# A change to a kernel

A Trainium2 kernel in raw Bass. Each change is traced through the code before it is run; then its result is given, and at the end why.

## The inputs

From the reference program:

~~~python
D_MODEL = 1024
BATCH = 1
SEQ = 256
DEPTH = 1
SSD_INNER = 2 * D_MODEL
SSD_HEAD_DIM = 64
SSD_HEADS = SSD_INNER // SSD_HEAD_DIM
SSD_GROUPS = 8
SSD_HEADS_PER_GROUP = SSD_HEADS // SSD_GROUPS
SSD_STATE = 128
SSD_CONV = 4
SSD_CHUNK = 128
SSD_CONV_DIM = SSD_INNER + 2 * SSD_GROUPS * SSD_STATE
SC_WIDTH = D_MODEL
SC_KERNEL = 3
N_EXPERTS = 64
TOP_K = 8
N_EXPERT_GROUPS = 8
TOPK_EXPERT_GROUPS = 4
D_EXPERT = 256
ROUTED_SCALE = 2.5
MOE_BLOCK = 128
LN_EPS = 1e-5
RMS_EPS = 1e-5
ALPHA = (2.0 * DEPTH) ** 0.25
BETA = (8.0 * DEPTH) ** -0.25
_IN_SIZES = (SSD_INNER, SSD_CONV_DIM, SSD_HEADS, SC_WIDTH, SC_WIDTH, SC_WIDTH, D_MODEL, D_MODEL)
IN_COLS = int(sum(_IN_SIZES))
IN_SPLITS = [int(v) for v in np.cumsum(_IN_SIZES)[:-1]]
DEPTH_2 = 2
HEAD_DIM = 64
FOX_HEADS = 8
FOX_WIDTH = FOX_HEADS * HEAD_DIM
POOL_GROUPS = 4
POOL_WINDOWS = (2, 4, 8, 16)
POOL_WIDTH = D_MODEL - FOX_WIDTH
POOL_GROUP_DIM = POOL_WIDTH // POOL_GROUPS
Q_BLOCK = 128
DECAY_LORA = 64
def setup_inputs(seed=0):
    out = dict(first_inputs(seed))
    for name, value in second_inputs(seed + 1).items():
        if name != "x":
            out[name + "_2"] = value
    return out
def setup_inputs(seed=0):
    import zlib
    import numpy as np
    out = dict(_drawn_inputs(seed))
    spreads = {}
    factors = {'ssd_conv_b': 8.0,
     'ssd_D': 7.569,
     'ssd_norm_w': 2.861,
     'hy_q_gain_2': 4.024,
     'hy_k_gain_2': 4.089,
     'rw_k_k_2': 6.462,
     'rw_ln_b_2': 6.932}
    for name, (base, spread) in spreads.items():
        noise = np.random.default_rng([zlib.crc32(name.encode()), seed]).standard_normal(out[name].shape)
        drawn = base * np.exp(spread * noise) if base else spread * noise
        out[name] = __import__('jax').numpy.asarray(drawn.astype(out[name].dtype))
    for name, factor in factors.items():
        out[name] = (out[name] * factor).astype(out[name].dtype)
    return out
~~~

## The kernel

This version passes the check below. Parts that the changes do not touch are left out, as marked.

~~~python
from contextlib import ExitStack
import concourse.bass as bass
from concourse import mybir
F32 = mybir.dt.float32
F32R = mybir.dt.float32r
ALU = mybir.AluOpType
ACT = mybir.ActivationFunctionType
AX_X = mybir.AxisListType.X
P = 128
T = 256
NT = T // P
D = 1024
KC = D // P
# ... lines 14 to 16 left out
HPG = HEADS // GROUPS
HD = 64
# ... lines 19 to 29 left out
CH = 64
# ... lines 31 to 35 left out
SLOTS = 6
TW = 2048
BANKS = 8
R_BUFS = (4, 14)
TILE_STAGES = [("ada1", 12), ("z", 8), ("xbc", 16), ("sc", 12), ("gates", 8), ("ssd_out", 8), ("sc_out", 4),
# ... lines 41 to 50 left out
def starts(stages):
    at, out = 0, {}
# ... lines 53 to 61 left out
TILES = starts(TILE_STAGES)
UNITS = starts(UNIT_STAGES)
N_TILES = TILES["end"]
# ... lines 65 to 71 stand in the diff
N_CONST = CONST["end"]
SSDP = starts([("dt_w", KC * HEADS), ("conv_w", 32 * 4), ("conv_b", 32), ("sc_w", KC * 3), ("norm_w", 16)])
# ... lines 74 to 76 left out
def build(nc, a, out, dbg=None):
    with ExitStack() as ctx:
# ... lines 79 to 82 left out
        arena = ctx.enter_context(nc.sbuf_tensor("arena", [P, 16 * TW], F32))
        arena_r = nc.alloc_sbuf_tensor_at("arena_r", [P, (R_BUFS[1] - R_BUFS[0]) * TW], F32R,
                                          offset=arena_at + R_BUFS[0] * TW * 4)
        cst = ctx.enter_context(nc.sbuf_tensor("cst", [P, N_CONST], F32))
        small = ctx.enter_context(nc.sbuf_tensor("small", [P, 520], F32))
# ... lines 88 to 94 stand in the diff
            if name not in sems:
                sems[name] = ctx.enter_context(nc.semaphore(name))
            return sems[name]
        def buf(i, n=1):
            return arena[:, i * TW:(i + n) * TW]
        def rbuf(i, n=1):
            return arena_r[:, (i - R_BUFS[0]) * TW:(i - R_BUFS[0] + n) * TW]
        def tok(ap):
            return ap.rearrange("p (t n) -> p t n", t=NT)
        def feat(ap):
            return ap.rearrange("p (c t) -> p c t", t=T)
        def const(name, n=P):
            return cst[:, CONST[name]:CONST[name] + n]
        def heads(ap, w=HD):
            return ap.rearrange("p (h d) -> p h d", d=w)
        def spread(ap, n):
            return ap.unsqueeze(2).to_broadcast([ap.shape[0], ap.shape[1], n])
        def rows(ap, n):
            return ap.unsqueeze(1).to_broadcast([ap.shape[0], n, ap.shape[1]])
        small_at = starts([("c", 8), ("st", 24), ("mv", 4), ("ms", 2), ("sq", 32), ("rs", 32), ("dt", 64), ("dA", 64),
                           ("dec", 64), ("G", 2 * (EXPERTS + 1)), ("p2", 84), ("one", 1)])
        def sml(name, n, off=0):
            at = small_at[name] + off
            return small[:, at:at + n]
# ... lines 119 to 124 left out
        def pb(stage, i):
            return ps[:, bank(stage, i), :]
# ... lines 127 to 131 left out
        def full(eng, stage, i):
            eng.wait_ge(sem(f"ps_full{bank(stage, i)}"), use(stage, i) + 1)
        def was_read(eng, stage, i):
            eng.wait_ge(sem(f"ps_read{bank(stage, i)}"), use(stage, i) + 1)
        def all_read(eng, stage, n):
            for i in range(max(0, n - BANKS), n):
                was_read(eng, stage, i)
        def units_in_bank(n, b):
            return (n - b + BANKS - 1) // BANKS
        def slot(stage, i):
            return (TILES[stage] + i) % SLOTS
        def loaded(pe, stage, i, rounds=0):
            pe.wait_ge(sem(f"w_loaded{slot(stage, i)}"), ((TILES[stage] + i) // SLOTS + 1 + rounds) * 16)
        def used(mm, stage, i):
            mm.then_inc(sem(f"w_used{slot(stage, i)}"), 1)
        def splits(stage, i, rounds=0):
# ... lines 148 to 162 left out
            def read(self, ins, stage, i):
                ins.then_inc(sem(f"ps_read{bank(stage, i)}"), 1)
                self.eng.wait_ge(sem(f"ps_read{bank(stage, i)}"), use(stage, i) + 1)
        for s in range(SLOTS):
            sem(f"w_loaded{s}")
            sem(f"w_used{s}")
# ... lines 169 to 173 left out
        hT = feat(buf(4))
# ... lines 175 to 181 left out
        ga, gb = feat(buf(12)), feat(buf(13))
        b14, b15 = buf(14), buf(15)
# ... lines 184 to 187 left out
        y_q = buf(3, 2).rearrange("p (q n) -> p q n", n=HPG * HD)
# ... lines 189 to 206 left out
        hT_hi, hT_lo = feat(rbuf(4)), feat(rbuf(13))
# ... lines 208 to 223 left out
        variant = [feat(buf(6)), feat(buf(7))]
        variant_hi, variant_lo = [feat(rbuf(11)), feat(rbuf(12))], [feat(rbuf(6)), feat(rbuf(7))]
        shifted = feat(buf(5))
        lora1 = buf(0, 2)[:, 0:KC * 288].rearrange("p (k n) -> p k n", n=288)
# ... lines 228 to 234 stand in the diff
        art = buf(4, 2).rearrange("p (c r t) -> p c r t", r=2, t=T)
        bTf, kTf = feat(buf(11)), feat(buf(12))
        arb = buf(0, 2).rearrange("p (t h n) -> p t h n", t=NT, h=RW_H)
        u_rw, yv, aT = tok(buf(7)), tok(b14), feat(buf(8))
# ... lines 239 to 260 left out
        def _(sp):
            for s in range(SLOTS):
                sp.dma_start(ring[:, s, :], a["weights"][s]).then_inc(sem(f"w_loaded{s}"), 16)
            with sp.Fori(1, N_TILES // SLOTS) as r:
                for s in range(SLOTS):
                    sp.wait_ge(sem(f"w_used{s}"), r)
                    sp.dma_start(ring[:, s, :], a["weights"][r * SLOTS + s]).then_inc(sem(f"w_loaded{s}"), 16)
            for n in range(N_TILES // SLOTS * SLOTS, N_TILES):
                sp.wait_ge(sem(f"w_used{n % SLOTS}"), n // SLOTS)
                sp.dma_start(ring[:, n % SLOTS, :], a["weights"][n]).then_inc(sem(f"w_loaded{n % SLOTS}"), 16)
# ... lines 271 to 279 left out
        def _(pool):
            def row(dst, src):
                return pool.dma_start(dst, src.to_broadcast([P, src.shape[1]]))
            pool.dma_start(sml("c", 8), a["c"]).then_inc(sem("c_in"), 16)
            pool_step = Steps(pool, "pool_order")
            pool.dma_start(x, a["x"][0].rearrange("(t p) n -> p t n", p=P)).then_inc(sem("x_in"), 16)
            pool.dma_start(cst[:], a["consts"]).then_inc(sem("const_in"), 16)
            row(buf(5, 2)[:, 0:3 * D], a["b_ada"][:, 0:3 * D]).then_inc(sem("b_ada1_in"), 16)
            pool.dma_start(ssdp, a["ssd_params"]).then_inc(sem("ssdp_in"), 16)
            pool.dma_start(b15[:, 616:1128], a["router_w"]).then_inc(sem("router_in"), 16)
            row(rows1, a["rows1"]).then_inc(sem("rows1_in"), 16)
# ... lines 291 to 318 left out
            row(buf(7, 2)[:, 0:3 * D], a["b_ada"][:, 3 * D:6 * D]).then_inc(sem("b_ada2_in"), 16)
            row(buf(6), a["ln1"]).then_inc(sem("ln1_in"), 16)
            pool.wait_ge(sem("x1_ready"), 1)
            row(buf(6), a["ln2"]).then_inc(sem("ln2_in"), 16)
            pool.wait_ge(sem("x2_ready"), 1)
            pool.dma_start(sml("p2", 84), a["p2_params"]).then_inc(sem("p2_in"), 16)
            pool.dma_start(b15[:, 0:64], a["f_w"]).then_inc(sem("f_w_in"), 16)
            row(b15[:, 64:200], a["rows2"]).then_inc(sem("rows2_in"), 16)
            pool.dma_start(b15[:, 256:768], a["pool_w"]).then_inc(sem("pool_w_in"), 16)
            pool.dma_start(b14, a["bands"]).then_inc(sem("bands_in"), 16)
            all_read(pool, "hy_out", 4)
            pool.dma_start(buf(0, 2)[:, 0:KC * 288], a["lora1"]).then_inc(sem("lora1_in"), 16)
# ... lines 331 to 343 stand in the diff
            def carry(mm):
# ... lines 345 to 349 left out
            def split(stage, i, rounds=0):
                pe.wait_ge(sem(f"w_split{slot(stage, i)}"), splits(stage, i, rounds))
            def three(dst, lhs, stage, tile, cols, start, stop):
                hi, lo = lhs
                w, rest = hi_of(stage, tile)[:, cols], ring_lo[:, slot(stage, tile), cols]
# ... lines 355 to 364 stand in the diff
                            head, mm = three(pb(stage, unit + t), [part[:, k, tokens(t)] for part in lhs], stage,
                                             tile + half, slice((k % 4) * 512, (k % 4 + 1) * 512),
                                             k == 0, k == KC - 1)
                            if k == 4 * half and t == 0:
                                carry(head)
                        if half:
                            filled(mm, stage, unit + t)
                    if not half:
                        used(mm, stage, tile)
                used_late(stage, tile + 1)
# ... lines 375 to 393 left out
            def turn(stage, unit, blocks):
                claim(pe, stage, unit)
                for n, src in enumerate(blocks):
                    mm = pe.transpose(pb(stage, unit)[0:src.shape[1], n * P:n * P + src.shape[0]], src, ident)
                    if n == 0 and len(blocks) > 1:
                        carry(mm)
                filled(mm, stage, unit)
            def turn_all(stage, src, chunks):
                for i in range(chunks // 2):
                    turn(stage, i, [src[:, t, (2 * i + c) * P:(2 * i + c + 1) * P] for c in range(2) for t in range(NT)])
# ... lines 404 to 447 left out
                def step(e, j, rounds=0, first=False, second=False):
                    warm = not first or before > 0
                    gate_up(e, j, rounds, 0, warm)
                    if not first:
                        turn_hidden(e - 1, 1, warm)
                        down(e - 1, down_tile(j - 1), rounds, 0, second, False)
                    gate_up(e, j, rounds, 1, warm)
                    turn_hidden(e, 0, warm)
                    if not first:
                        down(e - 1, down_tile(j - 1), rounds, 1, second, False)
# ... lines 458 to 486 left out
            modulation("ada1")
# ... lines 488 to 494 stand in the diff
            for t in range(NT):
# ... lines 496 to 523 left out
            for q in range(16):
# ... lines 525 to 540 left out
                else:
# ... lines 542 to 549 stand in the diff
                loaded(pe, "ssd_out", j)
# ... lines 551 to 556 left out
            pe.wait_ge(sem("lo_w_o"), 8)
# ... lines 558 to 629 left out
            experts("ffn0")
            pe.wait_ge(sem("acc_read"), 8)
# ... lines 632 to 646 stand in the diff
            was_read(pe, "lw", 0)
            was_read(pe, "la", 0)
# ... lines 649 to 660 left out
            pe.wait_ge(sem("logw"), 1)
# ... lines 662 to 665 left out
            for p in range(8):
                for t in range(NT):
# ... lines 668 to 677 stand in the diff
            all_read(pe, "kT", 4)
            def inverses(pair):
                both = (2 * pair, 2 * pair + 1)
                def unit(n, k):
# ... lines 682 to 691 left out
                for n in both:
                    t, p, tk = n // 8, n % 8, tokens(n // 8)
                    for j in range(2):
                        at = slice(HD * j, HD * j + HD)
                        i, dst = unit(n, j)
                        filled(pe.matmul(dst[:, 0:P], art[at, p, 0, tk], bTf[at, p, tk], start=True, stop=True), "inv", i)
                    for j in range(2):
                        at = slice(HD * j, HD * j + HD)
# ... lines 700 to 742 left out
            for c in range(4):
                t, lo = c // 2, CH * (c % 2)
                rs, tk = slice(lo, lo + CH), slice(c * CH, (c + 1) * CH)
# ... lines 746 to 771 left out
                if c < 3:
                    for b in range(2):
                        claim(pe, "seq", u + b)
                        for p in range(4 * b, 4 * b + 4):
                            dst = pb("seq", u + b)[:, (p % 4) * P:(p % 4 + 1) * P]
                            pr = slice(p * P, (p + 1) * P)
                            pe.matmul(dst, b_hat[rs, t, pr], u_rw[rs, t, pr], start=True, stop=False)
# ... lines 779 to 786 stand in the diff
            pe.wait_ge(sem("f1_ready"), 1)
            turn_all("f1T", h_tok, KC)
# ... lines 789 to 791 left out
        def _(act):
# ... lines 793 to 795 left out
            def copy_units(stage, n, dst, func=ACT.Copy):
                for i in range(n):
                    full(act, stage, i)
                    step.read(fn(dst(i), pb(stage, i), func), stage, i)
# ... lines 800 to 806 left out
            def round_tile(stage, i, rounds=0):
                loaded(act, stage, i, rounds)
                s = slot(stage, i)
                if stage not in EXPERTS_OF and i >= 3:
                    act.wait_ge(sem(f"w_used{slot(stage, i - 3)}"), (TILES[stage] + i - 3) // SLOTS + 1)
                fn(hi_of(stage, i), ring[:, s, :], ACT.Copy).then_inc(sem(f"w_hi{s}"), 1)
            def round_ahead(stage, u, n):
# ... lines 814 to 822 stand in the diff
                        fn(rbuf(4)[:, i * 512:(i + 1) * 512], pb(stage, i), ACT.Copy).then_inc(sem("hT_hi"), 1)
                    else:
                        for c in range(2):
                            fn(hT_hi[:, 2 * i + c, :], pb(stage, i)[:, c * T:(c + 1) * T], ACT.Copy,
                               scale=gain[:, 2 * i + c:2 * i + c + 1]).then_inc(sem("hT_hi"), 1)
            def root(n):
                roots[0] += 1
                act.wait_ge(sem("root_asked"), roots[0])
                step(fn(sml("rs", n), sml("sq", n), ACT.Sqrt), "root_done")
            def experts(stage):
# ... lines 833 to 836 left out
                def hidden(e, t, warm=True):
# ... lines 838 to 840 left out
                    fn(hidT_hi[:, t, :], ps[:, 6 + t, 0:T], ACT.Copy).then_inc(sem(f"hidT_hi{t}"), 1)
# ... lines 842 to 855 left out
                        one(i * 2 + j, j + 2, rounds=i - 1)
# ... lines 857 to 862 stand in the diff
            round_ahead("z", -1, 8)
            for i in range(4):
                full(act, "h1T", i)
                fn(rbuf(12)[:, i * 512:(i + 1) * 512], pb("h1T", i), ACT.Copy).then_inc(sem("hT_hi"), 1)
# ... lines 867 to 924 left out
            for j in range(8):
                act.wait_ge(sem("merged"), j + 1)
                fn(hT_hi[:, j, :], ga[:, j, :], ACT.Copy).then_inc(sem("hi_w_o"), 1)
# ... lines 928 to 933 stand in the diff
                step.read(fn(rt_scores[:, t, :], pb("router", t)[:, 0:EXPERTS], ACT.Sigmoid), "router", t)
            experts("moe")
            root(2)
# ... lines 937 to 942 stand in the diff
            step(fn(sml("dec", 16), sml("dA", 16), ACT.Ln, bias=1.0), "f_ln")
            hy = [q_tok, k_tok, v_tok, og, u_tok]
# ... lines 945 to 950 stand in the diff
            root(32)
            copy_units("qkT", 4, lambda i: buf(10)[:, i * 512:(i + 1) * 512])
# ... lines 953 to 964 left out
            for g in range(4):
                full(act, "pool", g)
                step.read(fn(pooledT[:, g, :], pb("pool", g)[:, 0:T], ACT.Copy), "pool", g)
            for g in range(4):
# ... lines 969 to 998 stand in the diff
            step.read(fn(lora_wa[64:128, :], pb("la", 0)[64:128, 0:T], ACT.Copy), "la", 0)
# ... lines 1000 to 1003 left out
            all_read(act, "w2", 4)
            step(fn(buf(11), buf(11), ACT.Sigmoid), "w_sigmoid")
# ... lines 1006 to 1012 stand in the diff
                act.wait_ge(sem("kk_done"), 1)
                act.wait_ge(sem("l_before"), i + 1)
                step(fn(p_cum[:, t, cols], pb("L", i), ACT.Exp))
                step.read(fn(p_inv[:, t, cols], pb("L", i), ACT.Exp, scale=-1.0), "L", i)
# ... lines 1017 to 1023 stand in the diff
                both = (2 * pair, 2 * pair + 1)
# ... lines 1025 to 1040 left out
                for n in both:
# ... lines 1042 to 1045 left out
                    u = inv_unit(n, 20)
# ... lines 1047 to 1054 stand in the diff
        @block.vector
        def _(dve):
            step = Steps(dve, "dve_order")
            ts, tt, stt = dve.tensor_scalar, dve.tensor_tensor, dve.scalar_tensor_tensor
            M, A, S = ALU.mult, ALU.add, ALU.subtract
            roots = [0]
            def inverse_root(n):
                roots[0] += 1
                dve.wait_ge(sem("root_done"), roots[0])
                step(dve.reciprocal(sml("rs", n), sml("rs", n)))
# ... lines 1065 to 1090 left out
            def rest_of_tile(stage, i, rounds=0):
                s = slot(stage, i)
                dve.wait_ge(sem(f"w_hi{s}"), splits(stage, i, rounds))
                tt(ring_lo[:, s, :], ring[:, s, :], hi_of(stage, i).bitcast(F32), S).then_inc(sem(f"w_split{s}"), 1)
            def rest_ahead(stage, u, n):
# ... lines 1096 to 1105 stand in the diff
                    dve.wait_ge(sem("hT_hi"), hT_hi_seen[0])
                    for c in range(chunks):
                        if gain is None:
                            at = slice(i * 512, (i + 1) * 512)
# ... lines 1110 to 1124 left out
            def experts(stage):
# ... lines 1126 to 1134 left out
                def hidden(e, t):
                    dve.wait_ge(sem(f"hidT_hi{t}"), before + e + 1)
                    tt(hidT_lo[:, t, :], ps[:, 6 + t, 0:T], hidT_hi[:, t, :].bitcast(F32), S).then_inc(sem(f"hidT{t}"), 1)
# ... lines 1138 to 1151 left out
                        one(i * 2 + j, j + 2, rounds=i - 1)
# ... lines 1153 to 1158 stand in the diff
            dve.wait_ge(sem("c_silu"), 1)
            step(dve.tensor_copy(c_cols, spread(sml("sq", 8), P)), "c_cols")
            dve.wait_ge(sem("x_in"), 16)
            layer_norm(h_tok, x)
            dve.wait_ge(sem("b_ada1_in"), 16)
# ... lines 1164 to 1173 stand in the diff
            dve.wait_ge(sem("rows1_in"), 16)
# ... lines 1175 to 1209 left out
            for q in range(16):
# ... lines 1211 to 1228 left out
                step(tt(y_q[:, q, :], y_q[:, q, :], zs[:, t, cols], M), "ssd_y")
# ... lines 1230 to 1248 stand in the diff
                full(dve, "w_o", i)
# ... lines 1250 to 1257 left out
            modulation("ada2", buf(7, 2), (mod_shift, mod_scale, mod_gate))
# ... lines 1259 to 1264 stand in the diff
            above, equal = rt[:, 272:336], rt[:, 336:400]
# ... lines 1266 to 1300 left out
            step(tt(x, x, rows(buf(6)[:, D:2 * D], NT), A), "x2_ready")
# ... lines 1302 to 1307 stand in the diff
            for t in range(NT):
# ... lines 1309 to 1314 left out
            for h in range(FOX_H):
                lf0, lf1 = lf[:, h:h + 1], lf[:, FOX_H + h:FOX_H + h + 1]
                step(ts(fgate[:, h, 0:P], gt, lf0, None, M), "fgate")
                step(ts(fgate[:, h, P:2 * P], ones, lf1, None, M), "fgate")
# ... lines 1319 to 1324 stand in the diff
            step(dve.tensor_reduce(sml("sq", 32), heads(buf(12)), AX_X, A))
# ... lines 1326 to 1339 left out
            for n in range(2 * FOX_H):
# ... lines 1341 to 1347 left out
                step(ts(sml("rs", 1, n), sml("ms", 1), -1.0, None, M), "att_max")
# ... lines 1349 to 1358 stand in the diff
                step.read(tt(x[:, t, cols], pb("hy_out", i), x[:, t, cols], A), "hy_out", i)
            rms_norm(h_tok, x, "f0_ready")
            hT_parts("f0T", p2("ffn_norm", 8))
            def ffn(stage):
                experts(stage)
                for i in range(4):
                    cols, t = slice(i % 2 * 512, i % 2 * 512 + 512), i // 2
# ... lines 1366 to 1372 stand in the diff
            before_use = {2: ("rw_r", 3), 3: ("rw_k", 3), 4: ("rw_v", 3), 5: ("lw", 0)}
            for n, m in enumerate((0, 2, 3, 1, 4, 5)):
                if n in before_use:
# ... lines 1376 to 1389 stand in the diff
                    cols, t = slice(i // 2 * 512, i // 2 * 512 + 512), i % 2
                    full(dve, stage, i)
                    step.read(tt(dst[:, t, cols], pb(stage, i), buf(3)[:, off + i // 2 * 512:off + i // 2 * 512 + 512], A),
# ... lines 1393 to 1429 stand in the diff
                for n in both:
# ... lines 1431 to 1455 left out
            for c in range(4):
                t, lo = c // 2, CH * (c % 2)
                rs = slice(lo, lo + CH)
# ... lines 1459 to 1468 left out
                if c < 3:
# ... lines 1470 to 1476 left out
                            step.read(dve.tensor_copy(new, ps_b), "seq", u + b)
# ... lines 1478 to 1485 stand in the diff
            step(tt(sq_h, y_h, y_h, M))
# ... lines 1487 to 1500 stand in the diff
                step.read(tt(x[:, t, cols], pb("rw_o", i), x[:, t, cols], A), "rw_o", i)
# ... lines 1502 to 1528 left out
def _weights(np, v):
    out = np.empty((N_TILES, P, TW), np.float32)
    at = [0]
# ... lines 1532 to 1541 left out
    def experts(each):
        waiting = None
        for g, u, d in each:
# ... lines 1545 to 1547 left out
            waiting = d.reshape(2, P, D).transpose(1, 0, 2).reshape(P, TW)
# ... lines 1549 to 1623 left out
~~~

## The check

Each version is built for the chip and then run in the instruction-level simulator with its race detector on. The run must end, and the outputs must be finite and agree with the reference within bounds. A version can fail by a data race, a semaphore race, a deadlock, NaN or inf, wrong values, a read of memory that it has not written, or a refusal by the build. The simulator fills memory that was never written with NaN and refuses most reads of bytes that still belong to an earlier tile.

## Change 1, to the kernel above

~~~diff
--- before.py
+++ after.py
@@ -65,7 +65,7 @@
 EXPERTS_BEFORE = {"moe": 0, "ffn0": EXPERTS + 1, "ffn1": EXPERTS + 1 + D_FF // F_E}
 EXPERTS_OF = {"moe": EXPERTS + 1, "ffn0": D_FF // F_E, "ffn1": D_FF // F_E}
 SPLIT = ("z", "w_o", "moe", "hy_in", "hy_out", "ffn0", "rw_r", "rw_k", "rw_v", "rw_o", "ffn1")
-FOLLOWS = {"a0T": "hy_in", "yoT": "rw_o", "h2T": "moe", "f0T": "ffn0", "f1T": "ffn1"}
+NEXT = {"moe": "hy_in", "ffn0": "rw_r"}
 CONST_COLS = [("ident", P), ("le", P), ("gt", P), ("ones", P), ("neg", P), ("low", P), ("rw", 2 * P),
               ("two", P), ("ind", 2), ("before", 64)]
 CONST = starts(CONST_COLS)
@@ -88,7 +88,9 @@
         twin_at = (nc.sbuf_base + 31) // 32 * 32
         twin = ctx.enter_context(nc.sbuf_tensor("twin", [P, TW + P], F32))
         twin_r = nc.alloc_sbuf_tensor_at("twin_r", [P, TW], F32R, offset=twin_at)
-        high = ctx.enter_context(nc.sbuf_tensor("high", [P, 2, TW], F32R))
+        spare_at = (nc.sbuf_base + 31) // 32 * 32
+        spare = ctx.enter_context(nc.sbuf_tensor("spare", [P, 2, TW], F32))
+        high = nc.alloc_sbuf_tensor_at("high", [P, 2, TW], F32R, offset=spare_at)
         ps = ctx.enter_context(nc.psum_tensor("ps", [P, BANKS, 512], F32))
         sems = {}
         def sem(name):
@@ -228,7 +230,8 @@
         lora2 = buf(1)[:, 512:512 + D]
         lora_wa, lora_g, lora_g2 = b14[:, 0:256], b14[:, 256:512], b14[0:32, 512:768]
         g2a, g2b = b14[:, D:2 * D], b15[0:32, D:2 * D]
-        logw, a_tok, g_tok, r_til, v_rw = tok(buf(11)), tok(buf(12)), tok(buf(13)), tok(buf(8)), tok(buf(10))
+        logw, a_tok, g_tok, r_til, v_rw = tok(buf(11)), tok(buf(12)), tok(spare[:, 0, :]), tok(buf(8)), tok(buf(10))
+        kk, rkk = tok(buf(13)), tok(spare[:, 1, :])
         a_til, b_hat, k_hat = tok(buf(6)), tok(buf(3)), tok(buf(9))
         r_tok = r_til
         p_cum, p_inv = tok(buf(4)), tok(buf(5))
@@ -331,13 +334,21 @@
             pool.dma_start(buf(1)[:, 512:512 + D], a["lora2"]).then_inc(sem("lora2_in"), 16)
             pool.dma_start(b14[:, D:2 * D], a["g2"][0:P, :]).then_inc(sem("g2_in"), 16)
             pool.dma_start(b15[0:32, D:2 * D], a["g2"][P:160, :]).then_inc(sem("g2_in"), 16)
+            row(b15[:, 0:D], a["rw_kk_ka"][:, 0:D]).then_inc(sem("kk_in"), 16)
             full(pool, "r0T", 3)
             row(buf(3), a["rw_w0a0"]).then_inc(sem("w0a0_in"), 16)
             full(pool, "lg", 1)
-            row(buf(6), a["rw_kk_ka"]).then_inc(sem("kkka_in"), 16)
+            row(buf(6)[:, 0:D], a["rw_kk_ka"][:, D:2 * D]).then_inc(sem("ka_in"), 16)
             row(buf(7)[:, 0:D], a["rw_rk"]).then_inc(sem("rk_in"), 16)
             full(pool, "inv", 16 * 21 - 1)
             row(buf(12), a["rw_ln"]).then_inc(sem("rw_ln_in"), 16)
+            pool.wait_ge(sem("rw_ln_in"), 16)
+            pool.wait_ge(sem("bonus"), 1)
+            all_read(pool, "g2", 4)
+            pool_step(pool.tensor_tensor(heads(buf(6)), heads(buf(10)), spread(sml("dec", 32), HD), ALU.mult))
+            pool_step(pool.tensor_tensor(tok(buf(6)), tok(buf(6)), rows(buf(12)[:, D:2 * D], NT), ALU.add))
+            pool_step(pool.tensor_tensor(tok(buf(6)), tok(buf(6)), g_tok, ALU.mult))
+            pool_step(pool.tensor_tensor(g_tok, g_tok, rows(buf(12)[:, 0:D], NT), ALU.mult), "y_parts")
         @block.tensor
         def _(pe):
             late = []
@@ -355,10 +366,12 @@
                 head = pe.matmul(dst, hi, w, start=start, stop=False, skip_group_check=True)
                 pe.matmul(dst, hi, rest, start=False, stop=False, skip_group_check=True)
                 return head, pe.matmul(dst, lo, w, start=False, stop=stop, skip_group_check=True)
-            def product_tok(stage, lhs, unit, tile):
+            def product_tok(stage, lhs, unit, tile, ready=None):
                 for t in range(NT):
                     claim(pe, stage, unit + t)
                 for half in range(2):
+                    if ready:
+                        ready(half)
                     split(stage, tile + half)
                     for t in range(NT):
                         for k in range(4 * half, 4 * half + 4):
@@ -488,7 +501,7 @@
             pe.wait_ge(sem("const_in"), 16)
             pe.wait_ge(sem("h1_ready"), 1)
             turn_all("h1T", h_tok, KC)
-            pe.wait_ge(sem("lo_h1T"), 1)
+            pe.wait_ge(sem("lo_h1T"), 4)
             for u in range(4):
                 product_tok("z", (h1_hi, hT_lo), 2 * u, 2 * u)
             pe.wait_ge(sem("ssdp_in"), 16)
@@ -542,8 +555,9 @@
                     was_read(pe, "ssd", 4 * g + 3)
                     small_product("ssd", 4 * q + 3, pb("ssd", 4 * q + 3)[:, 0:256],
                                   [(cF[:, g, tokens(1)], ssd_state[:, g, :])])
-            pe.wait_ge(sem("y_ready"), 1)
             for i in range(8):
+                if i % 4 == 0:
+                    pe.wait_ge(sem("y_ready"), i // 4 + 1)
                 turn("yT", i, [xs_tok[:, t, (2 * i + c) * P:(2 * i + c + 1) * P] for c in range(2) for t in range(NT)])
             all_read(pe, "yT", 8)
             for j in range(8):
@@ -632,15 +646,15 @@
             pe.wait_ge(sem("r0_ready"), 1)
             turn_all("r0T", h_tok, KC)
             for n, stage in enumerate(("rw_r", "rw_k", "rw_v")):
-                pe.wait_ge(sem("variant_lo"), n + 1)
                 for u in range(2):
-                    product_tok(stage, (variant_hi[n % 2], variant_lo[n % 2]), 2 * u, 2 * u)
+                    product_tok(stage, (variant_hi[n % 2], variant_lo[n % 2]), 2 * u, 2 * u,
+                                ready=lambda half: pe.wait_ge(sem("variant_lo"), 2 * n + half + 1))
             pe.wait_ge(sem("lora1_in"), 16)
-            pe.wait_ge(sem("variant"), 4)
+            pe.wait_ge(sem("variant"), 8)
             small_product("lw", 0, pb("lw", 0)[0:64, 0:T], [(lora1[:, k, 0:64], variant[1][:, k, :]) for k in range(KC)])
-            pe.wait_ge(sem("variant"), 5)
+            pe.wait_ge(sem("variant"), 10)
             small_product("la", 0, pb("la", 0)[64:128, 0:T], [(lora1[:, k, 64:128], variant[0][:, k, :]) for k in range(KC)])
-            pe.wait_ge(sem("variant"), 6)
+            pe.wait_ge(sem("variant"), 12)
             small_product("lg", 0, pb("lg", 0)[:, 0:T], [(lora1[:, k, 128:256], variant[1][:, k, :]) for k in range(KC)])
             small_product("lg", 1, pb("lg", 1)[0:32, 0:T], [(lora1[:, k, 256:288], variant[1][:, k, :]) for k in range(KC)])
             pe.wait_ge(sem("lora2_in"), 16)
@@ -668,10 +682,12 @@
                     mm = pe.matmul(pb("PC", 0)[:, p * 4 + 2 * t:p * 4 + 2 * t + 2], logw[:, t, p * P:(p + 1) * P],
                                    const("ind", 2), start=True, stop=True)
             filled(mm, "PC", 0)
-            pe.wait_ge(sem("rw_tilde"), 4)
+            pe.wait_ge(sem("rw_tilde"), 2)
             for p in range(8):
                 turn("artT", p, [src[:, t, p * P:(p + 1) * P] for src in (a_til, r_til) for t in range(NT)])
+            pe.wait_ge(sem("rw_tilde"), 3)
             turn_all("bT", b_hat, KC)
+            pe.wait_ge(sem("rw_tilde"), 4)
             turn_all("kT", k_hat, KC)
             all_read(pe, "artT", 8)
             all_read(pe, "bT", 4)
@@ -779,8 +795,10 @@
                             mm = pe.matmul(dst, k_hat[rs, t, pr], v_rw[rs, t, pr], start=False, stop=True)
                         filled(mm, "seq", u + b)
                     u += 2
-            pe.wait_ge(sem("rw_y"), 1)
-            turn_all("yoT", yv, KC)
+            for i in range(4):
+                if i % 2 == 0:
+                    pe.wait_ge(sem("rw_y"), i // 2 + 1)
+                turn("yoT", i, [yv[:, t, (2 * i + c) * P:(2 * i + c + 1) * P] for c in range(2) for t in range(NT)])
             all_read(pe, "yoT", 4)
             for u in range(2):
                 product_tok("rw_o", (hT_hi, hT_lo), 2 * u, 2 * u)
@@ -814,9 +832,10 @@
                 for i in ((0, 1, 2) if u < 0 else (2 * u + 3, 2 * u + 4)):
                     if i < n:
                         round_tile(stage, i)
+            def round_tiles(stage, *tiles):
+                for i in tiles:
+                    round_tile(stage, i)
             def hT_parts(stage, gain=None):
-                for i in range(2 if FOLLOWS[stage] in EXPERTS_OF else 3):
-                    round_tile(FOLLOWS[stage], i)
                 for i in range(4):
                     full(act, stage, i)
                     if gain is None:
@@ -857,6 +876,9 @@
                 for e in range(count // 2 * 2, count):
                     one(e, e, last=(e == count - 1))
                 hidden(count - 1, 1)
+                if stage in NEXT:
+                    round_tile(NEXT[stage], 0)
+                    round_tile(NEXT[stage], 1)
             act.wait_ge(sem("c_in"), 16)
             step(fn(sml("sq", 8), sml("c", 8), ACT.Silu), "c_silu")
             root(2)
@@ -928,6 +950,7 @@
             round_ahead("w_o", 0, 4)
             root(2)
             root(2)
+            round_tiles("moe", 0, 1)
             hT_parts("h2T")
             for t in range(NT):
                 full(act, "router", t)
@@ -937,6 +960,7 @@
             root(2)
             act.wait_ge(sem("p2_in"), 16)
             hT_parts("a0T", p2("mix_norm", 8))
+            round_tile("hy_in", 2)
             round_ahead("hy_in", 0, 10)
             act.wait_ge(sem("f_abs"), 1)
             step(fn(sml("dA", 16), sml("dA", 16), ACT.Exp, scale=-1.0), "f_exp")
@@ -945,6 +969,11 @@
             for i in range(10):
                 if i % 2 == 0 and i:
                     round_ahead("hy_in", i // 2, 10)
+                if i == 8:
+                    act.wait_ge(sem(f"w_used{slot('hy_in', 7)}"), (TILES["hy_in"] + 7) // SLOTS + 1)
+                    round_tile("hy_out", 0)
+                    act.wait_ge(sem(f"w_used{slot('hy_in', 8)}"), (TILES["hy_in"] + 8) // SLOTS + 1)
+                    round_tile("hy_out", 1)
                 full(act, "hy_in", i)
                 step.read(fn(hy[i // 2][:, i % 2, :], pb("hy_in", i), ACT.Sigmoid if i // 2 == 3 else ACT.Copy),
                           "hy_in", i)
@@ -969,30 +998,34 @@
                 full(act, "mix", g)
                 step.read(fn(catT[:, 4 + g, :], pb("mix", g)[:, 0:T], ACT.Copy, scale=p2("pool_scale", 4)[:, g:g + 1]),
                           "mix", g)
-            round_ahead("hy_out", -1, 4)
             copy_units("attT", 2, lambda i: buf(13)[:, i * 512:(i + 1) * 512])
             step(fn(rbuf(4), buf(13), ACT.Copy), "hi_catT")
-            round_ahead("hy_out", 0, 4)
+            round_tiles("hy_out", 2, 3)
+            round_tiles("ffn0", 0, 1)
             root(2)
             hT_parts("f0T", p2("ffn_norm", 8))
             experts("ffn0")
             root(2)
-            round_ahead("rw_r", -1, 12)
+            round_tile("rw_r", 2)
             scaled_feat("r0T", hT, p2("mix_norm", 8, 8))
-            act.wait_ge(sem("variant"), 1)
-            fn(rbuf(11), buf(6), ACT.Copy).then_inc(sem("variant_hi"), 1)
+            def round_variant(n):
+                for half in range(2):
+                    act.wait_ge(sem("variant"), 2 * n + half + 1)
+                    at = slice(half * D, (half + 1) * D)
+                    fn(rbuf(11 + n % 2)[:, at], buf(6 + n % 2)[:, at], ACT.Copy).then_inc(sem("variant_hi"), 1)
+            round_variant(0)
             for n, (stage, dst) in enumerate((("rw_r", r_tok), ("rw_k", k_hat), ("rw_v", v_rw))):
                 for i in range(4):
                     if i == 0 and n == 0:
-                        act.wait_ge(sem("variant"), 2)
-                        fn(rbuf(12), buf(7), ACT.Copy).then_inc(sem("variant_hi"), 1)
+                        round_variant(1)
                     if i % 2 == 0:
                         round_ahead("rw_r", 2 * n + i // 2, 12)
                     full(act, stage, i)
                     if i == 3 and n == 0:
-                        act.wait_ge(sem("variant"), 3)
-                        fn(rbuf(11), buf(6), ACT.Copy).then_inc(sem("variant_hi"), 1)
+                        round_variant(2)
                     step.read(fn(dst[:, i % 2, i // 2 * 512:(i // 2 + 1) * 512], pb(stage, i), ACT.Copy), stage, i)
+                    if i == 1 and n == 2:
+                        root(32)
             full(act, "lw", 0)
             step.read(fn(lora_wa[0:64, :], pb("lw", 0)[0:64, 0:T], ACT.Tanh), "lw", 0)
             full(act, "la", 0)
@@ -1006,7 +1039,6 @@
             all_read(act, "a2", 4)
             step(fn(buf(12), buf(12), ACT.Sigmoid), "a_sigmoid")
             copy_units("g2", 4, lambda i: g_tok[:, i % 2, i // 2 * 512:(i // 2 + 1) * 512])
-            root(32)
             for i in range(4):
                 cols, t = slice(i // 2 * 512, i // 2 * 512 + 512), i % 2
                 full(act, "L", i)
@@ -1017,7 +1049,11 @@
             step(fn(buf(6), buf(6), ACT.Exp), "p_before")
             full(act, "PC", 0)
             step.read(fn(sml("G", 32), pb("PC", 0)[:, 0:32], ACT.Exp), "PC", 0)
-            copy_units("artT", 8, lambda i: buf(4, 2)[:, i * 512:(i + 1) * 512])
+            for i in range(8):
+                if i == 4:
+                    act.wait_ge(sem("rw_tilde"), 4)
+                full(act, "artT", i)
+                step.read(fn(buf(4, 2)[:, i * 512:(i + 1) * 512], pb("artT", i), ACT.Copy), "artT", i)
             copy_units("bT", 4, lambda i: buf(11)[:, i * 512:(i + 1) * 512])
             copy_units("kT", 4, lambda i: buf(12)[:, i * 512:(i + 1) * 512])
             for pair in range(8):
@@ -1047,8 +1083,11 @@
                     full(act, "inv", u)
                     step.read(fn(aT[:, p, t * P:(t + 1) * P], pb("inv", u)[:, 0:P], ACT.Copy), "inv", u)
             root(32)
+            act.wait_ge(sem("rw_y"), 2)
+            round_ahead("rw_o", -1, 4)
             hT_parts("yoT")
             round_ahead("rw_o", 0, 4)
+            round_tiles("ffn1", 0, 1)
             root(2)
             hT_parts("f1T", p2("ffn_norm", 8, 8))
             experts("ffn1")
@@ -1096,10 +1135,11 @@
                 for i in ((0, 1, 2) if u < 0 else (2 * u + 3, 2 * u + 4)):
                     if i < n:
                         rest_of_tile(stage, i)
+            def rest_of_tiles(stage, *tiles):
+                for i in tiles:
+                    rest_of_tile(stage, i)
             hT_hi_seen = [0]
             def hT_parts(stage, gain=None):
-                for i in range(2 if FOLLOWS[stage] in EXPERTS_OF else 3):
-                    rest_of_tile(FOLLOWS[stage], i)
                 for i in range(4):
                     chunks = 1 if gain is None else 2
                     hT_hi_seen[0] += chunks
@@ -1153,6 +1193,9 @@
                 for e in range(count // 2 * 2, count):
                     one(e, e, last=(e == count - 1))
                 hidden(count - 1, 1)
+                if stage in NEXT:
+                    rest_of_tile(NEXT[stage], 0)
+                    rest_of_tile(NEXT[stage], 1)
                 for t in range(NT):
                     dve.wait_ge(sem(f"down_done{t}"), before + count)
             step(dve.memset(sml("one", 1), 1.0))
@@ -1164,10 +1207,13 @@
             modulation("ada1", buf(5, 2), (mod_shift, mod_scale, mod_gate))
             step(tt(h_tok, h_tok, rows(mod_scale, NT), M))
             step(tt(h_tok, h_tok, rows(mod_shift, NT), A), "h1_ready")
-            rest_ahead("z", -1, 8)
+            rest_of_tile("z", 0)
             hT_hi_seen[0] = 4
-            all_read(dve, "h1T", 4)
-            step(tt(rbuf(13), buf(4), rbuf(12).bitcast(F32), S), "lo_h1T")
+            for i in range(4):
+                at = slice(i * 512, (i + 1) * 512)
+                was_read(dve, "h1T", i)
+                step(tt(rbuf(13)[:, at], buf(4)[:, at], rbuf(12)[:, at].bitcast(F32), S), "lo_h1T")
+            rest_of_tiles("z", 1, 2)
             for u in range(3):
                 rest_ahead("z", u, 8)
             dt, dA, dec = sml("dt", 64), sml("dA", 64), sml("dec", 64)
@@ -1230,19 +1276,25 @@
             dve.wait_ge(sem("ssd_squares"), 1)
             step(ts(sml("sq", 16), sml("sq", 16), 1.0 / 256, EPS, M, A), "root_asked")
             inverse_root(16)
-            step(tt(y_q, y_q, spread(sml("rs", 16), 256), M), "y_ready")
+            for half in range(2):
+                y_4 = y_q.rearrange("p (t g) n -> p t g n", t=NT)[:, :, 4 * half:4 * half + 4, :]
+                rs_4 = sml("rs", 16).rearrange("p (t g) -> p t g", t=NT)[:, :, 4 * half:4 * half + 4]
+                step(tt(y_4, y_4, rs_4.unsqueeze(3).to_broadcast([P, NT, 4, 256]), M), "y_ready")
             for j in range(8):
                 full(dve, "ssd_out", j)
                 step.read(tt(ga[:, j, :], pb("ssd_out", j)[:, 0:T], ga[:, j, :], M), "ssd_out", j)
+            def rest_of_merged(j):
+                dve.wait_ge(sem("hi_w_o"), j + 1)
+                step(tt(hT_lo[:, j, :], ga[:, j, :], hT_hi[:, j, :].bitcast(F32), S), "lo_w_o")
             for j in range(8):
                 full(dve, "sc_out", j)
                 step.read(tt(gb[:, j, :], pb("sc_out", j)[:, 0:T], gb[:, j, :], M), "sc_out", j)
                 step(tt(ga[:, j, :], ga[:, j, :], gb[:, j, :], A), "merged")
-                if j in (3, 5, 7):
+                if j:
+                    rest_of_merged(j - 1)
+                if j in (2, 4, 6):
                     rest_of_tile("w_o", j // 2 - 1)
-            for j in range(8):
-                dve.wait_ge(sem("hi_w_o"), j + 1)
-                step(tt(hT_lo[:, j, :], ga[:, j, :], hT_hi[:, j, :].bitcast(F32), S), "lo_w_o")
+            rest_of_merged(7)
             rest_ahead("w_o", 0, 4)
             for i in range(4):
                 cols, t = slice(i // 2 * 512, i // 2 * 512 + 512), i % 2
@@ -1259,6 +1311,7 @@
             step(tt(h_tok, h_tok, rows(mod_scale, NT), M))
             step(tt(h_tok, h_tok, rows(mod_shift, NT), A), "h2_ready")
             hT_parts("h2T")
+            rest_of_tiles("moe", 0, 1)
             biased = rt[:, 0:128].rearrange("p (t e) -> p t e", t=NT)
             best = rt[:, 128:256].rearrange("p (q k) -> p q k", k=8)
             gs = rt[:, 256:272].rearrange("p (t g) -> p t g", t=NT)
@@ -1302,6 +1355,7 @@
             rms_norm(h_tok, x, "a0_ready")
             dve.wait_ge(sem("p2_in"), 16)
             hT_parts("a0T", p2("mix_norm", 8))
+            rest_of_tile("hy_in", 2)
             rest_ahead("hy_in", 0, 10)
             lf = sml("dt", 16)
             dve.wait_ge(sem("rows2_in"), 16)
@@ -1319,6 +1373,7 @@
                 step(ts(fgate[:, h, 2 * P:3 * P], gt, lf1, None, M), "fgate")
             for u in range(1, 4):
                 rest_ahead("hy_in", u, 10)
+            rest_of_tiles("hy_out", 0, 1)
             qk = heads(buf(5))
             all_read(dve, "hy_in", 10)
             step(tt(heads(buf(12)), qk, qk, M))
@@ -1349,10 +1404,10 @@
                 if n:
                     attend(n - 1)
             attend(15)
-            rest_ahead("hy_out", -1, 4)
             dve.wait_ge(sem("hi_catT"), 1)
             step(tt(rbuf(13), buf(13), rbuf(4).bitcast(F32), S), "lo_catT")
-            rest_ahead("hy_out", 0, 4)
+            rest_of_tiles("hy_out", 2, 3)
+            rest_of_tiles("ffn0", 0, 1)
             for i in range(4):
                 cols, t = slice(i // 2 * 512, i // 2 * 512 + 512), i % 2
                 full(dve, "hy_out", i)
@@ -1366,7 +1421,7 @@
                     step(tt(x[:, t, cols], ps[:, i, :], x[:, t, cols], A), "acc_read")
             ffn("ffn0")
             rms_norm(h_tok, x, "r0_ready")
-            rest_ahead("rw_r", -1, 12)
+            rest_of_tile("rw_r", 2)
             all_read(dve, "r0T", 4)
             step(tt(shifted[:, :, 1:T], hT[:, :, 0:T - 1], hT[:, :, 1:T], S))
             step(ts(shifted[:, :, 0:1], hT[:, :, 0:1], -1.0, None, M))
@@ -1376,14 +1431,25 @@
                     full(dve, *before_use[n])
                 for c in range(KC):
                     step(stt(out=variant[n % 2][:, c, :], in0=shifted[:, c, :], scalar=p2("mu", 1, m * KC + c),
-                             in1=hT[:, c, :], op0=M, op1=A), "variant" if c == KC - 1 else None)
-                if n < 3:
-                    dve.wait_ge(sem("variant_hi"), n + 1)
-                    step(tt(rbuf(6 + n % 2), buf(6 + n % 2), rbuf(11 + n % 2).bitcast(F32), S), "variant_lo")
+                             in1=hT[:, c, :], op0=M, op1=A), "variant" if c % 4 == 3 else None)
+                for half in range(2 if n < 3 else 0):
+                    dve.wait_ge(sem("variant_hi"), 2 * n + half + 1)
+                    at = slice(half * D, (half + 1) * D)
+                    step(tt(rbuf(6 + n % 2)[:, at], buf(6 + n % 2)[:, at], rbuf(11 + n % 2)[:, at].bitcast(F32), S),
+                         "variant_lo")
                 if 1 <= n < 4:
                     rest_ahead("rw_r", 2 * n - 2, 12)
                     if n < 3:
                         rest_ahead("rw_r", 2 * n - 1, 12)
+                if n == 3:
+                    dve.wait_ge(sem("kk_in"), 16)
+                    all_read(dve, "rw_k", 4)
+                    step(tt(kk, k_hat, rows(b15[:, 0:D], NT), M))
+                    step(tt(buf(12), buf(13), buf(13), M))
+                    step(dve.tensor_reduce(sml("sq", 32), heads(buf(12)), AX_X, A))
+                    step(ts(sml("sq", 32), sml("sq", 32), 1e-24, None, ALU.max), "root_asked")
+                    inverse_root(32)
+                    step(tt(heads(buf(13)), heads(buf(13)), spread(sml("rs", 32), HD), M))
             dve.wait_ge(sem("w0a0_in"), 16)
             for stage, dst, off in (("w2", logw, 0), ("a2", a_tok, D)):
                 for i in range(4):
@@ -1393,37 +1459,28 @@
                               stage, i)
             dve.wait_ge(sem("w_sigmoid"), 1)
             step(ts(buf(11), buf(11), -EXP_M_HALF, None, M), "logw")
-            kk, tmp = b_hat, tok(buf(4))
-            dve.wait_ge(sem("kkka_in"), 16)
-            all_read(dve, "rw_k", 4)
-            step(tt(kk, k_hat, rows(buf(6)[:, 0:D], NT), M))
-            step(tt(tmp, kk, kk, M))
-            step(dve.tensor_reduce(sml("sq", 32), heads(buf(4)), AX_X, A))
-            step(ts(sml("sq", 32), sml("sq", 32), 1e-24, None, ALU.max), "root_asked")
-            inverse_root(32)
-            step(tt(heads(buf(3)), heads(buf(3)), spread(sml("rs", 32), HD), M))
-            dve.wait_ge(sem("a_sigmoid"), 1)
-            step(ts(tmp, a_tok, -1.0, None, A))
-            step(tt(tmp, tmp, rows(buf(6)[:, D:2 * D], NT), M))
-            step(stt(out=buf(9), in0=buf(4), scalar=1.0, in1=buf(9), op0=A, op1=M))
-            bonus = sml("dec", 32)
-            rw_mask = const("rw", 2 * P).rearrange("p (m n) -> p m n", m=2)
+            tmp = tok(buf(4))
             dve.wait_ge(sem("rk_in"), 16)
             all_read(dve, "rw_r", 4)
-            step(tt(tmp, r_tok, k_hat, M))
-            step(tt(tmp, tmp, rows(buf(7)[:, 0:D], NT), M))
-            step(dve.tensor_reduce(bonus, heads(buf(4)), AX_X, A), "kk_done")
+            step(tt(rkk, r_tok, rows(buf(7)[:, 0:D], NT), M))
+            dve.wait_ge(sem("a_sigmoid"), 1)
+            dve.wait_ge(sem("ka_in"), 16)
+            step(stt(out=tmp, in0=a_tok, scalar=-1.0, in1=rows(buf(6)[:, 0:D], NT), op0=A, op1=M))
+            step(stt(out=buf(9), in0=buf(4), scalar=1.0, in1=buf(9), op0=A, op1=M), "kk_done")
+            step(tt(buf(3), buf(13), buf(12), M))
+            step(tt(rkk, rkk, k_hat, M))
             for i in range(4):
                 cols, t = slice(i // 2 * 512, i // 2 * 512 + 512), i % 2
                 full(dve, "L", i)
                 step(tt(a_til[:, t, cols], pb("L", i), logw[:, t, cols], S), "l_before")
             all_read(dve, "L", 4)
+            rw_mask = const("rw", 2 * P).rearrange("p (m n) -> p m n", m=2)
             step(tt(buf(8), buf(8), buf(4), M), "rw_tilde")
+            dve.wait_ge(sem("p_before"), 1)
+            step(stt(out=buf(6), in0=buf(13), scalar=-1.0, in1=buf(6), op0=M, op1=M), "rw_tilde")
+            step(tt(buf(3), buf(3), buf(5), M), "rw_tilde")
             step(tt(buf(9), buf(9), buf(5), M), "rw_tilde")
-            dve.wait_ge(sem("p_before"), 1)
-            step(stt(out=buf(6), in0=buf(3), scalar=-1.0, in1=buf(6), op0=M, op1=M), "rw_tilde")
-            step(tt(buf(3), buf(3), buf(12), M))
-            step(tt(buf(3), buf(3), buf(5), M), "rw_tilde")
+            step(dve.tensor_reduce(sml("dec", 32), heads(spare[:, 1, :]), AX_X, A), "bonus")
             all_read(dve, "kT", 4)
             for pair in range(8):
                 both = (2 * pair, 2 * pair + 1)
@@ -1478,8 +1535,7 @@
                     u += 2
                     step(tt(state_new, state_new, rows(const("two"), 8), M))
                     step(tt(state, state_new, spread(chunk_decay[:, :, c], P), M), "rw_state")
-            y, y_h, sq_h = b14, heads(b14), heads(buf(6))
-            dve.wait_ge(sem("rw_ln_in"), 16)
+            y_h, sq_h = heads(b14), heads(buf(8))
             step(dve.tensor_reduce(sml("sq", 32), y_h, AX_X, A))
             step(ts(sml("sq", 32), sml("sq", 32), 1.0 / HD, None, M))
             step(tt(y_h, y_h, spread(sml("sq", 32), HD), S))
@@ -1487,14 +1543,19 @@
             step(dve.tensor_reduce(sml("sq", 32), sq_h, AX_X, A))
             step(ts(sml("sq", 32), sml("sq", 32), 1.0 / HD, GN_EPS, M, A), "root_asked")
             inverse_root(32)
-            step(tt(y_h, y_h, spread(sml("rs", 32), HD), M))
-            step(tt(yv, yv, rows(buf(12)[:, 0:D], NT), M))
-            step(tt(yv, yv, rows(buf(12)[:, D:2 * D], NT), A))
-            step(tt(sq_h, heads(buf(10)), spread(bonus, HD), M))
-            step(tt(y, y, buf(6), A))
-            step(tt(y, y, buf(13), M), "rw_y")
+            dve.wait_ge(sem("y_parts"), 1)
+            for half in range(2):
+                def part(ap):
+                    return ap.rearrange("p (t h d) -> p t h d", t=NT, d=HD)[:, :, 8 * half:8 * half + 8, :]
+                rs_half = sml("rs", 32).rearrange("p (t h) -> p t h", t=NT)[:, :, 8 * half:8 * half + 8]
+                step(tt(part(b14), part(b14), rs_half.unsqueeze(3).to_broadcast([P, NT, 8, HD]), M))
+                step(tt(part(b14), part(b14), part(spare[:, 0, :]), M))
+                step(tt(part(b14), part(b14), part(buf(6)), A), "rw_y")
+            rest_of_tile("rw_o", 0)
             hT_parts("yoT")
+            rest_of_tiles("rw_o", 1, 2)
             rest_ahead("rw_o", 0, 4)
+            rest_of_tiles("ffn1", 0, 1)
             for i in range(4):
                 cols, t = slice(i // 2 * 512, i // 2 * 512 + 512), i % 2
                 full(dve, "rw_o", i)
~~~

### Trace

1. Hunks in order.
- FOLLOWS goes and NEXT comes. `high` becomes a F32R view of a new F32 `spare` [P,2,TW].
- `g_tok` moves to `spare[:,0]`, `rkk` takes `spare[:,1]`, and `kk` takes buf(13).
- Pool: kk row into b15[:,0:D], ka row into buf(6)[:,0:D], and four elementwise ops after rw_ln.
- PE: `ready` per half, `lo_h1T` at 4, `y_ready` in two parts, `variant` counts doubled, `rw_tilde` waits at 2/3/4, `rw_y` in two parts.
- ACT: tile rounding moved earlier, `round_variant` by halves, `root(32)` moved into rw_v, artT copies split.
- DVE: the matching subtractions, kk computed at n==3, reordered tilde products, `bonus`, and a final norm in halves.

2. Space and alignment. `spare` has the same bytes as the old `high`, and `spare_at` is rounded to 32 as `twin_at` is. There is no growth.

3. Does each tile still get rounded once?
- hy_in: 0,1 by NEXT, 2 after a0T, then round_ahead.
- hy_out: 0,1 at i==8, then 2,3. The old round_ahead(-1) gave 0,1,2 and (0,4) gave 3.
- rw_r: 0,1 by NEXT, then 2. rw_o: 0,1,2, then 3.
- moe, ffn0 and ffn1: 0,1.
- DVE lists the same tiles, so the w_hi and w_split counts agree.

4. Hi buffers for early rounding. At i==8 ACT waits for hy_in 7 before hy_out 0, and for hy_in 8 before hy_out 1. That is a distance of three in the global tile order, like `i - 3` in `round_tile`. Can tile 7's use arrive? It is held by `used_late` and carried by the head matmul of the product on tiles 8,9. That product needs tile 9, rounded at u=3 (i==6), and banks that ACT has already read. No cycle.

5. ffn0 0,1 are rounded right after hy_out 3, before PE has consumed hy_out. `round_tile` has no w_used wait for an expert stage. If expert tiles shared the three hi buffers, hy_out 1 or 2 could be overwritten. `hi_of` is left out. The missing w_used wait for experts would fit hi copies per ring slot, where `loaded` already implies the previous use of that slot. The same question covers ffn1 after rw_o 3, and hy_in 0,1 and rw_r 0,1 behind the last down product. It stays open, as a risk.

6. h1T. ACT makes four hi copies. DVE does four `was_read(i)` and four `lo_h1T` steps, and PE waits for 4. Block i covers columns i*512 of rbuf(12), buf(4) and rbuf(13). Consistent.

7. SSD halves. y_q has q = t*8+g, and half 0 scales groups 0..3, which are columns 0..1023 of each token tile. yT units 0..3 read chunks 0..7, the same columns. `y_ready` reaches 1, then 2, as PE waits at i=0 and i=4.

8. Merged loop. `rest_of_merged(j-1)` writes hT_lo, rbuf(13), the bytes of `gb`. At j=1 it writes chunk 0, which the "merged" add of j=0 has consumed; at the end it writes chunk 7. No unread gb chunk is hit. The w_o subtraction moves from j=3,5,7 to 2,4,6 with tiles 0,1,2 still. ACT's loop over j needs only `merged`, already raised for j-1, so nothing waits in a circle on the printed lines.

9. Variants. Per n, increments at c=3 and c=7 raise `variant` to 2n+1 and 2n+2. ACT waits the same, and DVE waits `variant_hi` 2n+half+1. PE's lambda is called within its own iteration, so n is right: first 1, last 6. Half 0 is columns 0..1023, chunks 0..3, and the product's half 0 uses k 0..3. The later waits 8, 10, 12 equal 2(n+1) for n=3,4,5. ACT's round 2 into rbuf(11) stays behind `full(rw_r,3)`.

10. kk at n==3. DVE waits kk_in and `all_read rw_k`. buf(12) held variant_hi[1], whose only reader is rw_k, finished by then. buf(13) was the ffn0 low part, consumed earlier. `root_asked` is answered by ACT at rw_v i==1, which needs PE's first two rw_v units. PE needs tile 11 for the second tile pair only, and `rest_ahead(…,4)` runs before the kk block anyway. No deadlock.

11. b15[:,0:D] is loaded after `all_read(pool,"hy_out",4)`. f_w, rows2 and pool_w there are consumed before hy_out. Whether ffn0 uses b15 is in lines left out; the existing g2 load already lands in b15[0:32, D:2D] during that time.

12. `spare` against `high`. rkk is written after `full(rw_v,3)`, so PE has read every high tile of rw_v. g_tok is written by ACT after g2. The next rounding, rw_o 0, follows `act.wait_ge(sem("rw_y"), 2)`, after the last DVE read of `spare[:,0]`. rkk's last read is the bonus reduction, which precedes that. Both lifetimes fit.

13. Algebra. tmp=(a-1)*ka, k_hat*=(tmp+1), b=kk*a, rkk=r*rk*k_hat with r unscaled and k updated. `kk_done` follows the last read of buf(4), so ACT may write p_cum. The l_before writes to buf(6) come after the ka read on the same queue.

14. Tilde order: buf(8)=1, buf(6)=2, buf(3)=3, buf(9)=4. PE transposes a and r at 2, b at 3, k at 4. ACT's artT 0..3 fills buf(4), whose last reader is the first product. From i==4 it fills buf(5), after `rw_tilde` 4, when both p_inv products are done. bT goes over logw and kT over a_tok, both dead.

15. Pool ops. All operands are in SBUF, so the Trainium skill's rule that GpSimd cannot touch PSUM is met. Pool waits rw_ln_in, `bonus`, the last inv unit and g2. The skill also warns that consecutive Pool instructions are no barrier between cores; these ops keep each partition to itself and go through `pool_step`. buf(6) is a_til; whether the inv and seq lines left out keep anything there is not shown. The result is y*rs*(w*g)+(bonus*v+b)*g, equal to the old formula. sq_h moves to buf(8), dead after the seq products.

16. Final halves. `part` picks eight heads, 512 columns per token tile. yoT units 0,1 read columns 0..511 after `rw_y` 1, and units 2,3 after 2. DVE's rw_o 0 waits for ACT, which waits for `rw_y` 2, already raised. No cycle.

17. Weighing. The waits and counts agree everywhere they are printed. The riskiest new access on the printed lines is `spare` over `high`, closed by `act.wait_ge(sem("rw_y"), 2)`. A data race by early expert-tile rounding (step 5) is the leading alternative, resting on the unseen `hi_of`. The forecast is a pass.

Verdict before the run: it passes the check (chance of passing: 69 in 100).

### Result

The version passed the check.

## Why change 1 passed

A near version failed with a data race:

~~~text
RaceCondition: Single-core race (core 0)
WRITE(arena) without proper synchronization with prior op READ(arena) which is DVE instruction #1333, but this WRITE is only synchronized with DVE instructions through #1331.
Prior Instruction I-10508 : DVE TensorTensor wait:S[rw_tilde]>=3 out=[dt.float32@arena_set+18432:[[32768, 128], [1, 2048]]] in=[dt.float32@arena_set+18432:[[32768, 128], [1, 2048]], dt.float32@arena_set+10240:[[32768, 128], [1, 2048]]] op=AluOpType.mult  update:S[rw_tilde]++1
[cut]
~~~

From that version to this one:

~~~diff
--- before.py
+++ after.py
@@ -1050,5 +1050,9 @@
             full(act, "PC", 0)
             step.read(fn(sml("G", 32), pb("PC", 0)[:, 0:32], ACT.Exp), "PC", 0)
-            copy_units("artT", 8, lambda i: buf(4, 2)[:, i * 512:(i + 1) * 512])
+            for i in range(8):
+                if i == 4:
+                    act.wait_ge(sem("rw_tilde"), 4)
+                full(act, "artT", i)
+                step.read(fn(buf(4, 2)[:, i * 512:(i + 1) * 512], pb("artT", i), ACT.Copy), "artT", i)
             copy_units("bT", 4, lambda i: buf(11)[:, i * 512:(i + 1) * 512])
             copy_units("kT", 4, lambda i: buf(12)[:, i * 512:(i + 1) * 512])
~~~

The easiest place to break was `p_inv`, which is `buf(5)`. The copies `buf(4, 2)[:, i * 512:(i + 1) * 512]` put artT units 0 to 3 into `buf(4)` and units 4 to 7 into `buf(5)`. The change lets PE start artT at `rw_tilde` 2, while the DVE products `buf(3)*buf(5)` and `buf(9)*buf(5)` raise it to 3 and 4. So `full(act, "artT", i)` alone orders ACT only behind `rw_tilde` 2. `act.wait_ge(sem("rw_tilde"), 4)` at `i == 4` orders the writes to `buf(5)` behind both reads. Units 0 to 3 need no such wait: the last printed read of `buf(4)` is the first product, `rw_tilde` 1.

The near version lacks that wait. Its message names the reader I-10508, DVE #1333, with output at 18432 = 9*2048 and input at 10240 = 5*2048, which is `buf(9)*buf(5)`. The write is ordered only through #1331, two steps earlier, which fits `rw_tilde` 2. The writer is cut from the message and is likely an artT copy with i of 4 or more. In the kernel before the change PE's `rw_tilde` wait of 4 protected this. The rule, that a write needs an ordered wait behind a prior read on another engine, comes from the message; the Trainium skill's architecture page likewise says engines run in parallel and order only by semaphores.

The trace in hindsight. The forecast was right. Step 14 decided it: it saw that ACT fills `buf(5)` from `i == 4` and closed it with `rw_tilde` 4, though step 17 ranked `spare` over `high` as riskier.

Step 10 is false where it says of buf(12) "whose only reader is rw_k": the DVE `variant_lo` subtraction for n=1 also reads `rbuf(12)`, but it goes through `step`, which makes DVE wait for it, so the conclusion stands.

Step 5 stayed open on the left-out `hi_of`, and steps 11 and 15 on left-out uses of `b15` and `buf(6)`. The result shows no race or wrong value from these in the simulator, and settles nothing about the chip.

To carry over. When a wait before a multi-unit product is lowered so it can start earlier, check each buffer that the product's evacuation overwrites against the reads that the old, higher wait had covered.
